# A change to a kernel

A Trainium2 kernel in raw Bass. Each change is traced through the code before it is run; then its result is given, and at the end why.

## The inputs

From the reference program:

~~~python
D_MODEL = 1024
BATCH = 1
SEQ = 512
DEPTH = 2
GRID_W = 64
Q_BLOCK = 128
RET_CHUNK = 128
NORM_EPS = 1e-6
DIFF_HEADS = 4
DIFF_HEAD_DIM = 64
DIFF_V_DIM = 2 * DIFF_HEAD_DIM
DIFF_WIDTH = DIFF_HEADS * DIFF_V_DIM
PARTIAL_ROT_DIM = DIFF_HEAD_DIM // 4
PARTIAL_ROPE_THETA = 500000.0
RET_HEADS = 4
RET_KEY_DIM = 128
RET_VAL_DIM = 128
RET_WIDTH = RET_HEADS * RET_VAL_DIM
RET_ROPE_THETA = 10000.0
GQA_Q_HEADS = 8
GQA_KV_HEADS = 2
GQA_GROUP = GQA_Q_HEADS // GQA_KV_HEADS
GQA_HEAD_DIM = 64
GQA_WIDTH = GQA_Q_HEADS * GQA_HEAD_DIM
AXIAL_DIM = GQA_HEAD_DIM // 2
AXIAL_ROPE_THETA = 10000.0
N_BRANCHES = 3
BRANCH_WIDTH = 512
D_FF = 4 * D_MODEL
IN_COLS = 7424
CTX_LEN = 256
D_MIX = D_MODEL
F_GROUPS = 4
F_GROUP_DIM = 64
F_WIDTH = F_GROUPS * F_GROUP_DIM
MLA_HEADS = 8
QK_NOPE_DIM = 64
QK_ROPE_DIM = 32
V_HEAD_DIM = 64
MLA_WIDTH = MLA_HEADS * V_HEAD_DIM
Q_LORA_RANK = 256
KV_LORA_RANK = 128
CONV_WIDTH = D_MIX - F_WIDTH - MLA_WIDTH
CONV_KERNEL = 31
N_MOD = 6
EPS = 1e-6
def setup_inputs(seed=0):
    out = dict(first_inputs(seed))
    for name, value in second_inputs(seed + 1).items():
        if name != "x":
            out[name + "_2"] = value
    return out
def setup_inputs(seed=0):
    import zlib
    import numpy as np
    out = dict(_drawn_inputs(seed))
    spreads = {}
    factors = {'diff_q_norm': 5.298,
     'diff_k_norm': 5.998,
     'diff_subln': 5.267,
     'ret_group_norm': 7.385,
     'gqa_q_norm': 8.0,
     'gqa_k_norm': 8.0,
     'ctx_2': 8.0,
     'c_ctx_2': 3.646,
     'b_mod_2': 5.203,
     'norm1_g_2': 8.0,
     'q_norm_g_2': 8.0,
     'w_uq_2': 3.764,
     'kv_norm_g_2': 8.0,
     'b_dw_2': 33.455,
     'conv_ln_g_2': 8.0,
     'conv_ln_b_2': 39.998,
     'norm2_g_2': 3.433}
    for name, (base, spread) in spreads.items():
        noise = np.random.default_rng([zlib.crc32(name.encode()), seed]).standard_normal(out[name].shape)
        drawn = base * np.exp(spread * noise) if base else spread * noise
        out[name] = __import__('jax').numpy.asarray(drawn.astype(out[name].dtype))
    for name, factor in factors.items():
        out[name] = (out[name] * factor).astype(out[name].dtype)
    return out
~~~

## The kernel

This version passes the check below. Parts that the changes do not touch are left out, as marked.

~~~python
import math
from contextlib import ExitStack
import numpy as np
import concourse.bass as bass
from concourse import mybir
F32 = mybir.dt.float32
F32R = mybir.dt.float32r
ACT = mybir.ActivationFunctionType
ALU = mybir.AluOpType
AX = mybir.AxisListType
P = 128
SEQ = 512
CTX = 256
ALL = SEQ + CTX
D = 1024
KT = D // P
DEPTH = 2
# ... lines 18 to 26 left out
QUARTERS = 4
RAW = 4
# ... lines 29 to 41 left out
MOD_COLS = 6 * KT
# ... lines 43 to 48 left out
class Step:
    def __init__(self, name, width=0, aux=None, branch=None, chunk=None, column=None, columns=None, d=None, dst=None,
                 gain=None, gate_reuse=None, h=None, hd=None, head=None, index=None, jt=None, kind=None, last=None,
                 layer=None, maps=None, n=None, norm=None, pair=None, part=None, qt=None, root=None, rope=None,
                 scale=None, score=None, slot=None, sq=None, t=None, table=None, tap=None, tile=None, tiles=None,
                 use=None, v=None, what=None):
        self.name, self.width = name, width
        self.aux, self.branch, self.chunk, self.column, self.columns, self.d = aux, branch, chunk, column, columns, d
        self.dst, self.gain, self.gate_reuse, self.h, self.hd, self.head = dst, gain, gate_reuse, h, hd, head
        self.index, self.jt, self.kind, self.last, self.layer, self.maps = index, jt, kind, last, layer, maps
        self.n, self.norm, self.pair, self.part, self.qt, self.root = n, norm, pair, part, qt, root
        self.rope, self.scale, self.score, self.slot, self.sq, self.t = rope, scale, score, slot, sq, t
# ... lines 61 to 66 stand in the diff
def head_schedule(layer, num):
    events, ends = [], []
    def put(at, name, **more):
        s = Step(name, **more)
        events.append((at, len(events), s))
        return s
# ... lines 73 to 92 left out
    def value(end, kind, hd=None):
# ... lines 94 to 119 left out
        for dst, column, name in (("q", DIFF_Q, "diff_q_norm"), ("k", DIFF_K, "diff_k_norm")):
# ... lines 121 to 126 left out
        for dst, column, scale in (("q", RET_Q, 1.0), ("k", RET_K, P ** -0.5)):
# ... lines 128 to 132 left out
    for n, (kind, part) in enumerate(order):
# ... lines 134 to 154 left out
    for h, places in enumerate(starts):
        at = places[0]
        made = put(at - 3, "decay", h=h, layer=layer, hd=rets[h])
        put(at - 2.4, "decay_exp", head=made)
        for t in range(4):
            unit = put(places[t], "ret_score", jt=t, hd=rets[h], head=made)
            put(places[t] + 0.3, "ret_weigh", score=unit)
# ... lines 162 to 170 stand in the diff
            branch = put(at, "branch", n=n, pair=pair)
            for t in range(2):
                put(at + PARTS * (t + 1), "gate", n=n, index=i, pair=pair, t=t, d=2 * pair + t, head=branch)
            at += 3 * PARTS
    return [s for _, _, s in sorted(events, key=lambda e: e[:2])]
def number_steps(order, num, last):
    for s in order:
        name = s.name
        if name == "part" and s.index == 0:
            s.head.chunk, s.head.tile = num["chunk"](), num["tile"]()
        elif name == "project":
# ... lines 182 to 185 left out
            if s.use == "value":
                s.earlier_turn, last["value_tile"] = last["value_turn"], s.tile
# ... lines 188 to 195 stand in the diff
            s.rope.root = num["root"]()
        elif name == "head_scale":
# ... lines 198 to 206 left out
            s.turn, s.tile = num["turn"](), last["value_tile"]
# ... lines 208 to 268 left out
            s.chunk, s.tile = num["chunk"](), num["tile"]()
# ... lines 270 to 285 left out
    width = SEQ if last else ALL
# ... lines 287 to 289 left out
    def chunk(use, column, slot=0):
# ... lines 291 to 346 left out
def number_mixer(order, num, mark):
    for s in order:
# ... lines 349 to 355 left out
        if s.name == "in":
            s.chunk = num["chunk"]()
            mark[s.use, s.slot] = s.tile
            if s.use == "conv_gate":
                s.conv, s.conv_tile = num["conv_in"](), mark["conv", s.slot]
# ... lines 361 to 366 stand in the diff
        elif s.name == "head_query":
            s.ropes = num["mla_rope"].n
            mark["query"] = s.tile
        elif s.name == "head_key":
            mark["key", s.h] = s.tile
# ... lines 372 to 412 left out
        num = self.num = {k: Seq() for k in (
            "max head chunk tile rope sq value swish aux root normed rot turn decay unit pair w attend final_sq "
            "conv_in conv_done conv_normed ring y key_rope mla_rope mla_peak mla_log mla_row mla_turned mla_att mla_out mid "
            "rank_normed "
            "gqa mean split final gate norm norm_tile mlp_tile residual x_turn").split()}
        last = {"value_turn": -1, "swish_tile": -1, "final": -1}
        self.layers = []
        for layer in range(DEPTH):
# ... lines 421 to 431 left out
        self.first_chunks, self.first_tiles = num["chunk"].n, self.context_tile
        mark, self.second = {}, []
        for layer in range(DEPTH):
# ... lines 435 to 446 left out
        for parts, after in ((self.layers, None), (self.second, self.final)):
# ... lines 448 to 455 left out
                    chunk=n["chunk"].n, tile=n["tile"].n, norm=n["norm"]())
# ... lines 457 to 492 left out
    for half in range(2):
# ... lines 494 to 504 left out
def build(nc, a, out):
    plan = Plan()
    ctx = ExitStack()
    with ctx:
        def sb(name, shape, dt=F32, scope=ctx):
            return scope.enter_context(nc.sbuf_tensor(name, shape, dt))
        def sem(name):
            return ctx.enter_context(nc.semaphore(name))
        whi = sb("whi", [P, RAW, 1024], F32R)
# ... lines 514 to 516 left out
        wlo = sb("wlo", [P, RAW, 1024], F32R)
        ident = sb("ident", [P, P])
        par = sb("par", [P, P])
        decays = sb("decays", [P, DEPTH * 2 * RET_HEADS])
        neg_lam = sb("neg_lam", [P, DEPTH])
        par_mod = sb("par_mod", [P, 2 * MOD_COLS])
# ... lines 523 to 529 stand in the diff
        uhi = sb("uhi", [P, KT, SEQ], F32R, one_scope)
        ulo = sb("ulo", [P, KT, SEQ], F32R, one_scope)
        turn = ExitStack()
# ... lines 533 to 564 left out
        turned = sb("turned", [P, 2, SEQ], scope=head_scope)
# ... lines 566 to 576 left out
        merge_scope = ExitStack()
        ghi = sb("ghi", [P, KT, SEQ], F32R, merge_scope)
        glo = sb("glo", [P, KT, SEQ], F32R, merge_scope)
        sb("place_of_fsq", [P, SEQ], scope=merge_scope)
# ... lines 581 to 586 stand in the diff
        sb("place_of_y0", [P, 4 * ALL], scope=turn)
        zf = sb("zf", [P, 2, ALL], scope=turn)
        pq2 = sb("pq2", [P, 2, 512], scope=turn)
# ... lines 590 to 597 left out
        yhi = sb("yhi", [P, KT, ALL], F32R)
        ylo = sb("ylo", [P, KT, ALL], F32R)
        sb("end_of_cacc", [P, 2 * (CONV_OUT - ALL)])
        turn = ExitStack()
# ... lines 602 to 604 left out
        turn = ExitStack()
# ... lines 606 to 610 left out
        turn = ExitStack()
# ... lines 612 to 631 left out
        k2 = sb("k2", [P, 2, ALL])
# ... lines 633 to 636 left out
        ps = ctx.enter_context(nc.psum_tensor("ps", [P, 8, 512], F32))
        AUX, SCORE, TURN, ATT = 2, 4, 6, 7
        TURNED, OUT = 4, 6
        raw_in = [sem(f"raw_in{r}") for r in range(RAW)]
        w_hi, w_split, chunk_done = sem("w_hi"), sem("w_split"), sem("chunk_done")
        half_in = sem("half_in")
        x_in, param_in, const_in, out_done = sem("x_in"), sem("param_in"), sem("const_in"), sem("out_done")
        pool_const, x_turned, h_in, par_turned, par_ready = (
            sem("pool_const"), sem("x_turned"), sem("h_in"), sem("par_turned"), sem("par_ready"))
        small_sums, small_exp, small_done = sem("small_sums"), sem("small_exp"), sem("small_done")
        bank_evac = [sem(f"bank_evac{b}") for b in range(2)]
        aux_free = [sem(f"aux_free{b}") for b in range(2)]
        score_free = [sem(f"score_free{b}") for b in range(2)]
        turn_evac, att_free = sem("turn_evac"), sem("att_free")
        sq_ready, sq_used, rstd_ready, qn_ready = sem("sq_ready"), sem("sq_used"), sem("rstd_ready"), sem("qn_ready")
        rot_done, rope_done, turn_done, score_done = sem("rot_done"), sem("rope_done"), sem("turn_done"), sem("score_done")
        max_ready, weights_ready, attended = sem("max_ready"), sem("weights_ready"), sem("attended")
        swish_ready, decay_sum, decay_ready = sem("swish_ready"), sem("decay_sum"), sem("decay_ready")
        fsq_ready, fsq_used, mean_done, gqa_hi = sem("fsq_ready"), sem("fsq_used"), sem("mean_done"), sem("gqa_hi")
        v_ready, hi_ready, lo_ready = sem("v_ready"), sem("hi_ready"), sem("lo_ready")
        pe_passed = sem("pe_passed")
        m_square = sem("m_square")
        norm_summed = sem("norm_summed")
        root_uses = {}
# ... lines 661 to 668 stand in the diff
            sem("mla_column"), sem("mla_turned"), sem("mla_attended"), sem("mla_att_free"))
        turned_free = [sem(f"turned_free{b}") for b in range(2)]
        second_const = sem("second_const")
        rank_normed, conv_zero, conv_sig, conv_in = (
            sem("rank_normed"), sem("conv_zero"), sem("conv_sig"), sem("conv_in"))
        conv_summed, conv_sq, conv_y, conv_gate, conv_out = (
            sem("conv_summed"), sem("conv_sq"), sem("conv_y"), sem("conv_gate"), sem("conv_out"))
        key_rope, hh_turned = sem("key_rope"), sem("hh_turned")
        block = ctx.enter_context(nc.Block())
        def bank_wait(eng, sems, n):
            if n >= 2:
                eng.wait_ge(sems[n % 2], n // 2)
        def bank_done(eng, sems, n):
            eng.wait_ge(sems[n % 2], n // 2 + 1)
# ... lines 683 to 685 left out
        def ring(n):
            return ps[:, 2 * (n % 2):2 * (n % 2) + 2, :].rearrange("p b c -> p (b c)")
        mid = ps[:, 4:6, :].rearrange("p b c -> p (b c)")
        def pieces(width, first=0):
            return [(lo, min(lo + 512, width)) for lo in range(first, width, 512)]
        @block.sync
        def _(sp):
# ... lines 693 to 710 left out
            for l in range(DEPTH):
                for i, name in enumerate(("ret_decay_fwd", "ret_decay_bwd")):
                    at = (2 * l + i) * RET_HEADS
                    sp.dma_start(drow[0:1, at:at + RET_HEADS], a[name][l:l + 1]).then_inc(param_in, 16)
                    n += 1
            assert n == PARAM_DMAS
            def slot(chunk):
                if chunk >= RAW:
                    sp.wait_ge(chunk_done, chunk - RAW + 1)
                return chunk % RAW
            def column_chunk(chunk, w, column):
# ... lines 722 to 728 stand in the diff
                        with sp.Fori(0, KT // RAW) as i:
                            for n in range(RAW):
                                j = RAW * i + n
                                at = first + KT * half + n
                                r = at % RAW
                                sp.wait_ge(chunk_done, 2 * KT * q + RAW * i + (at - RAW + 1))
                                if half == 0:
                                    src = w1[:, :, bass.ds(P * KT * q + P * j, P)]
                                else:
# ... lines 738 to 743 stand in the diff
                def half_chunk(chunk, dst, first, second):
                    nonlocal halves
                    r = slot(chunk)
                    view = dst(wraw[:, r, :])
                    sp.dma_start(view[0], first).then_inc(half_in, 16)
                    halves += 1
# ... lines 750 to 758 stand in the diff
                            half_chunk(whole.chunk, lambda x: [
                                x.rearrange("p (k two c) -> p k two c", two=2, c=64)[:, :, i] for i in range(2)],
                                w[:, :, at:at + 64], w[:, :, at + 256:at + 320])
                        else:
                            column_chunk(whole.chunk, a["w_in"][l], whole.columns)
                    elif step.name == "branch":
# ... lines 765 to 769 left out
                        else:
                            r = slot(step.chunk)
                            sp.dma_start(wraw[:, r, :].rearrange("p (k c) -> p k c", c=2 * P),
                                         w.rearrange("(k p) c -> p k c", p=P)).then_inc(raw_in[r], 16)
                    elif step.name == "gate":
# ... lines 775 to 781 stand in the diff
            sp.wait_ge(chunk_done, plan.first_chunks)
            for b in range(2):
                bank_done(sp, bank_evac, plan.first_tiles - 2 + b)
            sp.dma_start(crow[:, :, :], a["ctx_2"][0].rearrange("(t p) d -> p t d", p=P)).then_inc(second_in, 16)
# ... lines 786 to 789 left out
            sp.dma_start(mats2[:, :, :], a["mats2"].rearrange("m p c -> p m c")).then_inc(second_in, 16)
            sp.dma_start(dft_features[:, :], a["dft_features"]).then_inc(second_in, 16)
            sp.dma_start(mla_ropes[:, :, :], a["mla_ropes"].rearrange("m p c -> p m c")).then_inc(second_in, 16)
            for s in plan.second:
                l = s.layer
                if l:
                    before = plan.second[l - 1]
                    sp.wait_ge(chunk_done, before.out.chunk + 1)
                sp.dma_start(wuq[:, :, :], a["w_uq_2"][l].rearrange("(k p) c -> p k c", p=P)).then_inc(static_in, 16)
                sp.dma_start(wukv[:, :, :], a["w_ukv_2"][l].rearrange("p (h c) -> p h c", c=P)).then_inc(static_in, 16)
# ... lines 800 to 809 left out
                sp.wait_ge(chunk_done, last_in + 1)
                for i in range(2):
                    sp.dma_start(dft[:, i], a["dft_positions"][i].rearrange("(k p) c -> p k c", p=P)).then_inc(dft_in, 16)
# ... lines 813 to 815 left out
            sp.wait_ge(y_ready, KT)
            sp.dma_start(out[0].rearrange("(t p) d -> p t d", p=P), yrow[:, :, :]).then_inc(out_done, 16)
            sp.wait_ge(out_done, 16)
        @block.gpsimd
        def _(pool):
            pool.memset(ones_row[:, :], 1.0).then_inc(pool_const, 1)
            pool.memset(ident[:, :], 0.0).then_inc(pool_const, 1)
            pool.wait_ge(pool_const, 2)
            pool.affine_select(out=ident[:, :], in_=ident[:, :], compare_op=ALU.not_equal, fill=1.0, base=0,
                               pattern=[[-1, P]], channel_multiplier=1).then_inc(pool_const, 1)
            pool.wait_ge(pool_const, 3)
# ... lines 827 to 832 stand in the diff
        @block.tensor
        def _(pe):
            def chunk_product(bank, slot, width, tile, x_hi, x_lo, ks, part=None, split=None, ready=None):
                whs = whi[:, slot].rearrange("p (k c) -> p k c", c=width)[:, :, tile * P:(tile + 1) * P]
                wls = wlo[:, slot].rearrange("p (k c) -> p k c", c=width)[:, :, tile * P:(tile + 1) * P]
                n = len(ks)
                for i, k in enumerate(ks):
                    if part is not None and i not in part:
                        continue
                    if split is not None:
                        pe.wait_ge(lo_ready, split + k + 1)
                    if ready is not None and k in ready:
                        pe.wait_ge(*ready[k])
# ... lines 846 to 858 left out
            pe.transpose(ps[:, TURN, 0:P], prow[:, :], ident[:, :]).then_inc(par_turned, 1)
            pe.matmul(ps[:, SCORE, 0:16], ones_row[:, :], drow[:, :], start=True, stop=True).then_inc(par_turned, 1)
            pe.wait_ge(const_in, 16 * CONST_DMAS)
            pe.wait_ge(small_sums, 1)
            pe.matmul(ps[:, SCORE + 1, 0:4], mats[:, 4, :], small[:, 16:20], start=True, stop=True)\
                .then_inc(par_turned, 1)
            def norm(n):
                pe.wait_ge(sq_used, n.sq + n.tiles)
# ... lines 867 to 872 stand in the diff
                    if step.name in ("part", "project"):
                        whole, i = (step.head, step.index) if step.name == "part" else (step, PARTS - 1)
                        if i == 0:
                            pe.wait_ge(w_split, whole.chunk + 1)
                            bank_wait(pe, bank_evac, whole.tile)
                        last = chunk_product(ps[:, whole.tile % 2], whole.chunk % RAW, P, 0, uhi, ulo, range(KT),
                                             range(KT * i // PARTS, KT * (i + 1) // PARTS),
# ... lines 880 to 897 stand in the diff
                        bank_wait(pe, aux_free, r.sum_aux)
                        pe.matmul(ps[:, AUX + r.sum_aux % 2], mats[:, 3, :], sq[:, r.sq % 2], start=True, stop=True)\
                            .then_inc(sq_used, 1)
                    elif step.name == "rotate":
# ... lines 902 to 906 left out
                        bank_wait(pe, aux_free, r.rot_aux)
# ... lines 908 to 975 left out
                    elif step.name == "gate":
                        pe.wait_ge(w_split, step.chunk + 1)
                        bank_wait(pe, bank_evac, step.tile)
                        chunk_product(ps[:, step.tile % 2], step.chunk % RAW, P, 0, uhi, ulo, range(KT))\
                            .then_inc(chunk_done, 1)
                with pe.Fori(0, KT // RAW) as i:
                    for b in range(RAW):
                        chunk, tile = s.out.chunk + b, s.out.tile + b
                        pe.wait_ge(w_split, RAW * i + (chunk + 1))
                        pe.wait_ge(bank_evac[tile % 2], RAW // 2 * i + tile // 2)
                        chunk_product(ps[:, tile % 2], chunk % RAW, P, 0, ghi, glo, range(KT),
                                      split=s.heads_split_end - KT if b == 0 else None).then_inc(chunk_done, 1)
                norm(s.norm2)
                with pe.Fori(0, QUARTERS) as q:
                    for half in range(2):
                        made = {k: (m_lo, KT * q + (s.mlp.tile_m + max(k, 5) + 3)) for k in (0, 6, 7)}
                        x_hi, x_lo = (mhi, mlo) if half else (uhi, ulo)
                        with pe.Fori(0, KT // RAW) as i:
                            for b in range(RAW):
                                chunk, tile = s.mlp.chunk + KT * half + b, s.mlp.tile + KT * half + b
                                pe.wait_ge(w_split, 2 * KT * q + RAW * i + (chunk + 1))
                                pe.wait_ge(bank_evac[tile % 2], KT * q + RAW // 2 * i + tile // 2)
# ... lines 998 to 1014 stand in the diff
                bank_done(pe, bank_evac, plan.first_tiles - 2 + b)
            pe.wait_ge(second_in, 16 * SECOND_DMAS)
            for i in range(2):
                bank_wait(pe, bank_evac, plan.context_tile + i)
# ... lines 1019 to 1026 left out
            pe.transpose(mid[:, P:P + 124], prow2[0:124, 1, :], ident[0:124, 0:124]).then_inc(mid_done, 1)
# ... lines 1028 to 1033 left out
            for s in plan.second:
# ... lines 1035 to 1037 left out
                for step in s.mixer:
# ... lines 1039 to 1124 left out
                    elif name == "mla_peak":
# ... lines 1126 to 1129 left out
                        bank_wait(pe, bank_evac, step.tile)
# ... lines 1131 to 1141 left out
                    elif name == "mla_row":
                        pe.wait_ge(mla_column, step.log + 1)
                        bank_wait(pe, bank_evac, step.tile)
                        for t in range(step.width // P):
                            last = pe.matmul(ring(step.tile)[0:CSUM + 1, P * t:P * (t + 1)], columns[:, t:t + CSUM + 1],
                                             ident[:, :], start=True, stop=True)
                        last.then_inc(ring_done, 1)
# ... lines 1149 to 1155 stand in the diff
                            last = pe.matmul(bank, k2[0:QK + 1, step.h % 2, at:at + P], q2[0:QK + 1, step.h % 3, 0:SEQ],
                                             start=True, stop=True)
# ... lines 1158 to 1163 left out
                    elif name == "mla_attend":
                        k = step.index
                        if k == 0:
                            pe.wait_ge(mla_att_free, step.outs)
# ... lines 1168 to 1188 left out
                    elif name == "conv_norm":
                        pe.wait_ge(conv_sq, step.conv + 1)
                        bank_wait(pe, bank_evac, step.tile)
# ... lines 1192 to 1196 left out
                    elif name == "conv_map":
                        pe.wait_ge(conv_out, s.layer + 1)
                        bank_wait(pe, bank_evac, step.tile)
                        for lo, hi in pieces(step.width):
                            for k in range(2):
# ... lines 1202 to 1216 stand in the diff
                        made = {k: (m_lo, KT * q + (s.mlp.tile_m + max(k, 5) + 3)) for k in (0, 6, 7)}
                        x_hi, x_lo = (yhi, ylo) if half else (u2hi, u2lo)
                        with pe.Fori(0, KT // RAW) as i:
                            for b in range(RAW):
                                chunk, tile = s.mlp.chunk + KT * half + b, s.mlp.tile + KT * half + b
                                pe.wait_ge(w_split, 2 * KT * q + RAW * i + (chunk + 1))
                                pe.wait_ge(bank_evac[tile % 2], KT * q + RAW // 2 * i + tile // 2)
                                wide_chunk_product(ring(tile), chunk % RAW, x_hi, x_lo, s.width,
                                                   s.norm2.v if half == b == 0 else None,
                                                   made if half and b == 0 else None).then_inc(chunk_done, 1)
            wide_norm(plan.final)
            for j in range(KT):
                pe.wait_ge(v_ready, plan.final.v + j + 1)
                n = plan.final_tile + j
                if j < 2:
                    bank_wait(pe, bank_evac, n)
# ... lines 1233 to 1239 left out
        def _(act):
# ... lines 1241 to 1247 left out
            for k in range(KT):
                act.wait_ge(x_turned, k + 1)
                act.activation(h[:, k, :], ps[:, k % 2, :], ACT.Copy).then_inc(h_in, 1)
            act.wait_ge(par_turned, 2)
            act.activation(par[:, :], ps[:, TURN, 0:P], ACT.Copy).then_inc(par_ready, 1)
            act.activation(small[:, 0:16], ps[:, SCORE, 0:16], ACT.Exp).then_inc(small_exp, 1)
            act.wait_ge(par_turned, 3)
            act.activation(small[:, 20:24], ps[:, SCORE + 1, 0:4], ACT.Exp).then_inc(small_exp, 1)
# ... lines 1256 to 1263 stand in the diff
                act.activation(whi[:, r], wraw[:, r], ACT.Copy).then_inc(w_hi, 1)
            def hi_after(chunk):
# ... lines 1266 to 1316 left out
            for s in plan.layers:
                norm(s.norm1)
                for step in s.heads:
                    if step.name == "project":
                        act.wait_ge(chunk_done, step.chunk + 1)
# ... lines 1322 to 1331 left out
                        elif step.use == "value":
                            if step.earlier_turn >= 0:
                                act.wait_ge(turn_done, step.earlier_turn + 1)
                            act.activation(vT[:, :], bank, ACT.Copy).then_inc(bank_evac[step.tile % 2], 1)
                        else:
                            if step.earlier_tile >= 0:
# ... lines 1338 to 1344 stand in the diff
                        r = step.rope
                        act.wait_ge(sq_used, r.sq + 1)
                        root_of(r.root, r.sum_aux, 64, NORM_EPS, (qn_ready, r.norm + 1))
                    elif step.name == "value_turned":
# ... lines 1349 to 1352 left out
                        act.activation(gv[:, :, :] if s_.hd is None else vb[:, s_.hd % 2],
                                       ps[:, TURN].rearrange("p (t e) -> p t e", t=4), ACT.Copy).then_inc(turn_evac, 1)
# ... lines 1355 to 1627 left out
        def _(dve):
            dve.sem_inc(m_lo, 2)
            links = [0]
            def link(ins):
                links[0] += 1
                ins.then_inc(dve_linked, 1)
                dve.wait_ge(dve_linked, links[0])
# ... lines 1635 to 1650 left out
            for l in range(DEPTH):
                init = 0.8 - 0.6 * math.exp(-0.3 * l)
                c = par[:, ROW["diff_subln"] + l:ROW["diff_subln"] + l + 1]
                link(dve.tensor_scalar(c, c, 1.0 - init, None, ALU.mult))
                link(dve.scalar_tensor_tensor(neg_lam[:, l:l + 1], small[:, 21 + 2 * l:22 + 2 * l], -init,
# ... lines 1656 to 1665 stand in the diff
                dve.tensor_tensor(wlo[:, r], wraw[:, r], whi[:, r].bitcast(F32), ALU.subtract).then_inc(w_split, 1)
            def lo_before(chunk):
                if chunk + LO_AHEAD < plan.chunks:
                    weight_lo(chunk + LO_AHEAD)
# ... lines 1670 to 1673 left out
            def rest(n, dst, hi, v=None):
                dve.wait_ge(hi_ready, n + 1)
                dve.tensor_tensor(dst, vst[:, n % 2] if v is None else v, hi.bitcast(F32), ALU.subtract).then_inc(lo_ready, 1)
# ... lines 1677 to 1692 left out
            def norm(n, gain):
                inverse_root(n.root)
                for j in range(n.tiles):
                    buffer_wait(dve, lo_ready, n.v + j)
                    dve.scalar_tensor_tensor(vst[:, (n.v + j) % 2], h[:, j], par[:, gain + j:gain + j + 1],
                                             root[:, n.root % 2], ALU.mult, ALU.mult).then_inc(v_ready, 1)
# ... lines 1699 to 1705 left out
            for s in plan.layers:
                l = s.layer
                norm(s.norm1, ROW["attn_norm"] + KT * l)
                for step in s.heads:
                    if step.name == "part" and step.index == 0:
                        lo_before(step.head.chunk)
                    elif step.name == "project" and step.use == "swish":
# ... lines 1713 to 1724 stand in the diff
                        bank_done(dve, bank_evac, r.tile)
                        dve.scalar_tensor_tensor(rawb[:, r.n % 2], rawb[:, r.n % 2], par[:, r.gain:r.gain + 1],
                                                 root[:, r.root % 2], ALU.mult, ALU.mult).then_inc(qn_ready, 1)
# ... lines 1728 to 1819 left out
                    elif step.name == "gate":
# ... lines 1821 to 1829 left out
                        elif step.index == 2:
                            buffer_wait(dve, lo_ready, step.v)
# ... lines 1832 to 1835 left out
                with dve.Fori(0, KT // RAW) as i:
                    for b in range(RAW):
                        weight_lo(s.out.chunk + b + LO_AHEAD, i)
                        dve.wait_ge(chunk_done, RAW * i + (s.out.chunk + b + 1))
# ... lines 1840 to 1845 stand in the diff
                        for b in range(RAW):
                            weight_lo(s.mlp.chunk + b + LO_AHEAD, turn + i)
                            dve.wait_ge(m_hi, KT * q + RAW * i + (s.mlp.tile_m + b + 1))
# ... lines 1849 to 1854 stand in the diff
                            weight_lo(s.mlp.chunk + KT + b + LO_AHEAD, turn + i)
                            dve.wait_ge(chunk_done, 2 * KT * q + RAW * i + (s.mlp.chunk + KT + b + 1))
# ... lines 1857 to 1862 stand in the diff
            dve.wait_ge(mid_evac, plan.param_mid + 1)
            for b in range(2):
                bank_done(dve, bank_evac, plan.first_tiles - 2 + b)
            for l in range(DEPTH):
# ... lines 1867 to 1906 left out
            for s in plan.second:
# ... lines 1908 to 1910 left out
                for step in s.mixer:
# ... lines 1912 to 1982 left out
                    elif name == "tap":
# ... lines 1984 to 1992 left out
                        else:
                            dve.wait_ge(dve_linked, last_tap)
                            ins = dve.scalar_tensor_tensor(total, x, g, total, ALU.mult, ALU.add)
# ... lines 1996 to 2082 left out
~~~

## The check

Each version is built for the chip and then run in the instruction-level simulator with its race detector on. The run must end, and the outputs must be finite and agree with the reference within bounds. A version can fail by a data race, a semaphore race, a deadlock, NaN or inf, wrong values, a read of memory that it has not written, or a refusal by the build. The simulator fills memory that was never written with NaN and refuses most reads of bytes that still belong to an earlier tile. The race detector takes semaphore waits and drains, with what follows from them, as order. Queue order serves between TensorE's matmuls and transposes, except in the row-tile case below; on another engine it does not order a compute instruction's write after an earlier compute instruction's read, whatever the distance. It also counts as data races, when nothing orders them, two engines on one PSUM bank and 32-partition quadrant, reads included; two matmuls from different row tiles of one tiling mode into one bank and quadrant; and two Pool instructions in which different Q7 cores both read or both write the same 16 partitions, the cores being counted from each operand's start partition. A wait on an engine's compute instruction covers its earlier compute instructions. Most reads of SBUF or PSUM bytes last written under another tensor's name are refused, padding included.

## Change 1, to the kernel above

~~~diff
--- before.py
+++ after.py
@@ -61,6 +61,7 @@
         self.table, self.tap, self.tile, self.tiles, self.use, self.v = table, tap, tile, tiles, use, v
         self.what = what
 UNIT_START, UNIT_SPACE = 18, 2.85
+MOD_GROUP = 3
 BRANCH_TILES = {"diff": (0, 1, 2, 3), "ret": (11, 8, 9, 10), "gqa": (4, 5, 6, 7)}
 BRANCH_KINDS = "diff", "ret", "gqa"
 RET_UNITS, RET_SCORES = (25, 30), (119.5, 134)
@@ -162,9 +163,6 @@
         att = put(at + 6.5, "attend", hd=rets[h], kind="ret", h=h, layer=layer)
         put(at + 6.9, "attended", head=att)
         finish(at + 6.5, att, "ret", h)
-    for i, end in enumerate(ends):
-        for c in range(MOD_COLS * i // len(ends), MOD_COLS * (i + 1) // len(ends)):
-            put(end - 0.9, "mod", layer=layer, column=c)
     at = ends[-1]
     for pair in range(KT // 2):
         for i, n in enumerate((0, 2, 1)):
@@ -188,8 +186,6 @@
             if s.use == "swish":
                 s.swish, s.earlier_tile = num["swish"](), last["swish_tile"]
                 last["swish_tile"] = s.tile
-        elif name == "mod":
-            s.chunk, s.tile = num["chunk"](), num["tile"]()
         elif name == "head_norm":
             s.rope.sum_aux = num["aux"]()
         elif name == "head_root":
@@ -361,6 +357,8 @@
                 s.keys = num["key_rope"].n
         elif s.name in ("fourier_map", "conv_map"):
             s.y = num["y"]()
+            if s.name == "conv_map":
+                mark[s.name, s.t] = s.tile
         elif s.name == "key_rotate":
             s.source, s.conv = mark["kr", 0], num["conv_in"].n
             s.key_rope, s.turned = num["key_rope"](), num["mla_turned"].n
@@ -523,7 +521,7 @@
         par_dw = sb("par_dw", [P, DEPTH * TAPS * 2])
         mod = sb("mod", [P, DEPTH, MOD_COLS, 2])
         silu = sb("silu", [P, KT, 2])
-        silu_parts = sb("silu_parts", [P, KT, 4], F32R)
+        silu_parts = sb("silu_parts", [P, KT, 32])
         one_scope = ExitStack()
         h = sb("h", [P, KT, SEQ], scope=one_scope)
         mats = sb("mats", [P, 5, P], scope=one_scope)
@@ -581,6 +579,8 @@
         sgm = sb("sgm", [P, 2, SEQ], scope=merge_scope)
         acc = sb("acc", [P, 2, SEQ], scope=merge_scope)
         mst = sb("mst", [P, 2, SEQ], scope=merge_scope)
+        mod_raw = sb("mod_raw", [P, MOD_GROUP, KT, P], scope=merge_scope)
+        mod_rows = sb("mod_rows", [P, MOD_GROUP * P], scope=merge_scope)
         merge_scope.close()
         one_scope.close()
         turn = ExitStack()
@@ -661,8 +661,9 @@
         m_hi, m_lo, act_passed, dve_linked = sem("m_hi"), sem("m_lo"), sem("act_passed"), sem("dve_linked")
         y_ready = sem("y_ready")
         second_in, static_in, dft_in = sem("second_in"), sem("static_in"), sem("dft_in")
-        silu_sig_ready, silu_made, silu_hi, silu_ready = (
-            sem("silu_sig_ready"), sem("silu_made"), sem("silu_hi"), sem("silu_ready"))
+        silu_sig_ready, silu_ready = sem("silu_sig_ready"), sem("silu_ready")
+        mod_in = [sem(f"mod_in{b}") for b in range(MOD_GROUP)]
+        mod_made, mod_kept, mod_turned = sem("mod_made"), sem("mod_kept"), sem("mod_turned")
         hh_in, ring_done, mid_done, mid_evac = sem("hh_in"), sem("ring_done"), sem("mid_done"), sem("mid_evac")
         y_hi, mla_rope, mla_max, mla_log = sem("y_hi"), sem("mla_rope"), sem("mla_max"), sem("mla_log")
         mla_column, mla_turned, mla_attended, mla_att_free = (
@@ -722,7 +723,7 @@
                 r = slot(chunk)
                 sp.dma_start(wraw[:, r, :].rearrange("p (k c) -> p k c", c=P),
                              w[:, column:column + P].rearrange("(k p) c -> p k c", p=P)).then_inc(raw_in[r], 16)
-            def mlp_chunks(first, w_in, w_out):
+            def mlp_chunks(first, w_in, w_out, w_mod=None):
                 w1 = w_in.rearrange("(k p) c -> p k c", p=P)
                 with sp.Fori(0, QUARTERS) as q:
                     for half in range(2):
@@ -738,6 +739,10 @@
                                     src = w_out[bass.ds(D * q, D), bass.ds(P * j, P)].rearrange("(k p) c -> p k c", p=P)
                                 sp.dma_start(wraw[:, r, :].rearrange("p (k c) -> p k c", c=P), src)\
                                   .then_inc(raw_in[r], 16)
+                                if w_mod is not None and n:
+                                    c = P * MOD_GROUP * (2 * KT // RAW * q + i) + P * (MOD_GROUP * KT // RAW * half + n - 1)
+                                    sp.dma_start(mod_raw[:, n - 1], w_mod[:, :, bass.ds(c, P)])\
+                                      .then_inc(mod_in[n - 1], 16)
             halves = 0
             for s in plan.layers:
                 l = s.layer
@@ -750,9 +755,7 @@
                     sp.wait_ge(half_in, 16 * halves)
                     sp.dma_start(view[1], second).then_inc(raw_in[r], 16)
                 for step in s.heads:
-                    if step.name == "mod":
-                        column_chunk(step.chunk, a["w_mod_2"][step.layer], P * step.column)
-                    elif step.name == "part" and step.index == 0:
+                    if step.name == "part" and step.index == 0:
                         whole = step.head
                         if whole.kind == "pair":
                             w, at = a["w_in"][l].rearrange("(k p) c -> p k c", p=P), whole.columns
@@ -775,7 +778,8 @@
                         column_chunk(step.chunk, a["w_in"][l], GATES + D * step.n + P * step.d)
                 for j in range(KT):
                     column_chunk(s.out.chunk + j, a["w_out"][l], P * j)
-                mlp_chunks(s.mlp.chunk, a["w_mlp_in"][l], a["w_mlp_out"][l])
+                mlp_chunks(s.mlp.chunk, a["w_mlp_in"][l], a["w_mlp_out"][l],
+                           a["w_mod_2"][l].rearrange("(k p) c -> p k c", p=P))
             first_in = [step for step in plan.second[0].mixer if step.name == "in"][:HI_AHEAD]
             for step in first_in:
                 column_chunk(step.chunk, a["w_in_2"][0], step.column)
@@ -827,6 +831,7 @@
             pool.wait_ge(chunk_done, plan.first_chunks)
             for b in range(2):
                 bank_done(pool, bank_evac, plan.first_tiles - 2 + b)
+            pool.wait_ge(mod_turned, 2 * KT // RAW * QUARTERS * DEPTH)
             pool.memset(columns[:, :], 0.0).then_inc(second_const, 1)
             pool.wait_ge(second_const, 1)
             pool.memset(k2[QK:QK + 1, :, :], 1.0).then_inc(second_const, 1)
@@ -867,6 +872,21 @@
                 bank_wait(pe, aux_free, n.aux)
                 pe.matmul(ps[:, AUX + n.aux % 2], mats[:, 4, :], root[:, n.root % 2], start=True, stop=True)\
                     .then_inc(norm_summed, 1)
+            def mod_product(b, group):
+                pe.wait_ge(mod_in[b], 16 * group + 16)
+                pe.wait_ge(mod_kept, MOD_GROUP * group + (b + 1))
+                for half in range(2):
+                    for lane in range(4):
+                        k = 4 * half + lane
+                        last = pe.matmul(ps[32 * lane:32 * (lane + 1), SCORE + b, 0:P], silu_parts[:, k, :],
+                                         mod_raw[:, b, k], start=(half == 0), stop=(half == 1))
+                last.then_inc(mod_made, 1)
+            def mod_turn(group):
+                pe.wait_ge(mod_kept, MOD_GROUP * group + 2 * MOD_GROUP)
+                for c in range(MOD_GROUP):
+                    last = pe.transpose(ps[:, ATT, P * c:P * (c + 1)], mod_rows[:, P * c:P * (c + 1)], ident[:, :])
+                last.then_inc(mod_turned, 1)
+            pe.wait_ge(silu_ready, 1)
             for s in plan.layers:
                 norm(s.norm1)
                 for step in s.heads:
@@ -880,18 +900,6 @@
                                              s.norm1.v if whole.chunk == s.norm1.chunk else None)
                         if step.name == "project":
                             last.then_inc(chunk_done, 1)
-                    elif step.name == "mod":
-                        pe.wait_ge(w_split, step.chunk + 1)
-                        pe.wait_ge(silu_ready, 1)
-                        bank_wait(pe, bank_evac, step.tile)
-                        whs = whi[:, step.chunk % RAW].rearrange("p (k c) -> p k c", c=P)
-                        wls = wlo[:, step.chunk % RAW].rearrange("p (k c) -> p k c", c=P)
-                        for k in range(KT):
-                            pe.matmul(ps[:, step.tile % 2, 0:4], whs[:, k], silu_parts[:, k, :], start=(k == 0),
-                                      stop=False)
-                            last = pe.matmul(ps[:, step.tile % 2, 0:4], wls[:, k], silu_parts[:, k, :],
-                                             start=False, stop=(k == KT - 1))
-                        last.then_inc(chunk_done, 1)
                     elif step.name == "head_norm":
                         r = step.rope
                         pe.wait_ge(sq_ready, r.sq + 1)
@@ -998,17 +1006,24 @@
                                 chunk_product(ps[:, tile % 2], chunk % RAW, P, 0, x_hi, x_lo, range(KT),
                                               split=s.norm2.v if half == b == 0 else None,
                                               ready=made if half and b == 0 else None).then_inc(chunk_done, 1)
+                                group = 2 * KT // RAW * q + i + (2 * KT // RAW * QUARTERS * s.layer + KT // RAW * half)
+                                if b < MOD_GROUP:
+                                    mod_product(b, group)
+                                else:
+                                    mod_turn(group)
             def wide_chunk_product(out, slot, x_hi, x_lo, width, split=None, ready=None):
                 whs = whi[:, slot].rearrange("p (k c) -> p k c", c=P)
                 wls = wlo[:, slot].rearrange("p (k c) -> p k c", c=P)
-                for lo, hi in pieces(width):
-                    for k in range(KT):
-                        if split is not None and lo == 0:
-                            pe.wait_ge(lo_ready, split + k + 1)
-                        if ready is not None and lo == 0 and k in ready:
-                            pe.wait_ge(*ready[k])
+                for k in range(KT):
+                    if split is not None:
+                        pe.wait_ge(lo_ready, split + k + 1)
+                    if ready is not None and k in ready:
+                        pe.wait_ge(*ready[k])
+                    for lo, hi in pieces(width):
                         pe.matmul(out[:, lo:hi], whs[:, k], x_hi[:, k, lo:hi], start=(k == 0), stop=False)
+                    for lo, hi in pieces(width):
                         pe.matmul(out[:, lo:hi], whs[:, k], x_lo[:, k, lo:hi], start=False, stop=False)
+                    for lo, hi in pieces(width):
                         last = pe.matmul(out[:, lo:hi], wls[:, k], x_hi[:, k, lo:hi], start=False, stop=(k == KT - 1))
                 return last
             for b in range(2):
@@ -1149,7 +1164,6 @@
                     elif name == "mla_turned":
                         if step.index == 0:
                             bank_done(pe, bank_evac, step.row_tile)
-                        bank_wait(pe, turned_free, step.turned)
                         bank = ps[:, TURNED + step.turned % 2]
                         if step.kind == "main":
                             at = P * step.index
@@ -1202,15 +1216,17 @@
                                 last = pe.matmul(ring(step.tile)[:, lo:hi], wpw[:, k, P * step.t:P * (step.t + 1)],
                                                  cu[:, k, lo:hi], start=(k == 0), stop=(k == 1))
                         last.then_inc(ring_done, 1)
-                for b in range(2):
-                    bank_done(pe, bank_evac, s.mixed_tiles - 2 + b)
-                pe.wait_ge(mla_att_free, s.mixed_outs)
+                made = {5: (mla_att_free, s.mixed_outs)}
+                for t in range(2):
+                    n = s.marks["conv_map", t]
+                    made[6 + t] = (bank_evac[n % 2], n // 2 + 1)
                 with pe.Fori(0, KT // RAW) as i:
                     for b in range(RAW):
                         chunk, tile = s.out.chunk + b, s.out.tile + b
                         pe.wait_ge(w_split, RAW * i + (chunk + 1))
                         pe.wait_ge(bank_evac[tile % 2], RAW // 2 * i + tile // 2)
-                        wide_chunk_product(ring(tile), chunk % RAW, yhi, ylo, s.width).then_inc(chunk_done, 1)
+                        wide_chunk_product(ring(tile), chunk % RAW, yhi, ylo, s.width,
+                                           ready=None if b else made).then_inc(chunk_done, 1)
                 wide_norm(s.norm2)
                 with pe.Fori(0, QUARTERS) as q:
                     for half in range(2):
@@ -1256,8 +1272,6 @@
             act.activation(silu[:, :, :], par[:, ROW["c_2"]:ROW["c_2"] + 2 * KT].rearrange("p (v k) -> p k v", v=2),
                            ACT.Sigmoid).then_inc(silu_sig_ready, 1)
             load_exp_and_log()
-            act.wait_ge(silu_made, 1)
-            act.activation(silu_parts[:, :, 0:2], silu[:, :, :], ACT.Copy).then_inc(silu_hi, 1)
             def weight_hi(chunk, turn=0):
                 r = chunk % RAW
                 act.wait_ge(raw_in[r], 16 * turn + (16 * (chunk // RAW) + 16))
@@ -1338,7 +1352,7 @@
                                 bank_done(act, bank_evac, step.earlier_tile)
                             sigmoid(gateb[:, step.hd % 2], bank).then_inc(swish_ready, 1)
                         hi_after(step.chunk)
-                    elif step.name in ("mod", "branch"):
+                    elif step.name == "branch":
                         hi_after(step.chunk)
                     elif step.name == "head_root":
                         exp_and_log()
@@ -1656,10 +1670,9 @@
                                               small[:, 20 + 2 * l:21 + 2 * l], ALU.add, ALU.subtract))
             dve.wait_ge(silu_sig_ready, 1)
             c = par[:, ROW["c_2"]:ROW["c_2"] + 2 * KT].rearrange("p (v k) -> p k v", v=2)
-            dve.tensor_tensor(silu[:, :, :], silu[:, :, :], c, ALU.mult).then_inc(silu_made, 1)
-            dve.wait_ge(silu_hi, 1)
-            dve.tensor_tensor(silu_parts[:, :, 2:4], silu[:, :, :], silu_parts[:, :, 0:2].bitcast(F32), ALU.subtract)\
-                .then_inc(silu_ready, 1)
+            link(dve.memset(silu_parts[:, :, :], 0.0))
+            dve.tensor_tensor(silu_parts[:, :, 0:2], silu[:, :, :], c, ALU.mult).then_inc(silu_ready, 1)
+            dve.sem_inc(mod_kept, MOD_GROUP)
             def weight_lo(chunk, turn=0):
                 dve.wait_ge(w_hi, RAW * turn + (chunk + 1))
                 r = chunk % RAW
@@ -1713,12 +1726,6 @@
                         dve.wait_ge(swish_ready, step.swish + 1)
                         dve.tensor_tensor(gateb[:, step.hd % 2], gateb[:, step.hd % 2], ps[:, step.tile % 2], ALU.mult)\
                             .then_inc(bank_evac[step.tile % 2], 1)
-                    elif step.name == "mod":
-                        lo_before(step.chunk)
-                        dve.wait_ge(chunk_done, step.chunk + 1)
-                        dve.tensor_reduce(mod[:, step.layer, step.column, :],
-                                          ps[:, step.tile % 2, 0:4].rearrange("p (s v) -> p v s", v=2), axis=AX.X,
-                                          op=ALU.add).then_inc(bank_evac[step.tile % 2], 1)
                     elif step.name == "head_scale":
                         r = step.rope
                         inverse_root(r.root)
@@ -1840,6 +1847,16 @@
                         add_tile(s.out.tile + b, RAW * i + b)
                         sum_square(s.norm2, total, sq, i, b)
                 norm(s.norm2, ROW["mlp_norm"] + KT * l)
+                def mods(b, l, group):
+                    made = 2 * KT // RAW * QUARTERS * l + group
+                    if b < MOD_GROUP:
+                        dve.wait_ge(mod_made, MOD_GROUP * made + (b + 1))
+                        dve.tensor_copy(mod_rows[:, P * b:P * (b + 1)], ps[:, SCORE + b, 0:P]).then_inc(mod_kept, 1)
+                    else:
+                        dve.wait_ge(mod_turned, made + 1)
+                        parts = ps[:, ATT, 0:MOD_GROUP * P].rearrange("p (c s x) -> p c x s", c=MOD_GROUP, x=32)
+                        dve.tensor_reduce(mod[:, l, bass.ds(MOD_GROUP * group, MOD_GROUP), :], parts[:, :, 0:2, :],
+                                          axis=AX.X, op=ALU.add)
                 def quarter(q, n=None):
                     turn = 2 * KT // RAW * q
                     with dve.Fori(0, KT // RAW) as i:
@@ -1849,6 +1866,7 @@
                             dve.tensor_tensor(mlo[:, bass.ds(RAW * i + b, 1), :], mst[:, b % 2:b % 2 + 1],
                                               mhi[:, bass.ds(RAW * i + b, 1), :].bitcast(F32), ALU.subtract)\
                                 .then_inc(m_lo, 1)
+                            mods(b, l, turn + i)
                     total = clear_sum(n, root) if n else None
                     with dve.Fori(0, KT // RAW) as i:
                         for b in range(RAW):
@@ -1857,6 +1875,7 @@
                             add_tile(s.mlp.tile + b, RAW * i + b)
                             if n:
                                 sum_square(n, total, sq, i, b)
+                            mods(b, l, turn + i + KT // RAW)
                 with dve.Fori(0, QUARTERS - 1) as q:
                     quarter(q)
                 quarter(QUARTERS - 1, s.next_norm)
~~~

### Trace

1. The diff in order.
- `MOD_GROUP = 3`; "mod" steps, their chunks and tiles go; conv_map marks its tile.
- `silu_parts` becomes fp32 [P,8,32]; `mod_raw` (12288 B) and `mod_rows` (1536 B) join merge_scope; semaphores `mod_in[3]`, `mod_made`, `mod_kept`, `mod_turned` appear.
- SP loads three w_mod blocks per four MLP chunks.
- Pool gains a `mod_turned` wait.
- PE gains `mod_product` (banks 4, 5, 6), `mod_turn` (bank 7) and a `silu_ready` wait. `wide_chunk_product` is reordered, the `turned_free` wait goes, and the output waits become `made`.
- ACT loses the high split of silu.
- DVE zeroes and fills `silu_parts`, seeds `mod_kept`, and gains `mods`.

2. Numbering. KT = 8, RAW = 4, MOD_COLS = 48. Each layer loses 48 chunks and 48 tiles. Both counts are multiples of 4, so slots and tile parity stay for the steps after a layer's heads. ACT's `hi_after` and DVE's `lo_before` lose the same steps together, so both split streams still step on the same chunks.

3. Is every column loaded once? c = 128·(3·(4q+i) + 6·half + n−1), which is column 3·(4q+i+2·half)+n−1. First trip: columns 0, 1, 2. Middle (q=1, half=1, i=0): group 6, columns 18 to 20. Last (q=3, half=1, i=1): group 15, columns 45 to 47. PE's group is the same plus 16·layer, and DVE's `turn + i` and `turn + i + 2` match. Coverage is exact.

4. Can the DMA overwrite `mod_raw[:, b]` while PE reads it? SP at n = b+1 first waits `chunk_done` for chunk `at - RAW`, position b+1 of the previous group. PE's order there is product b, `mod_product(b)`, product b+1 with the increment. PE completes matmuls in program order, so the wait covers the reads. Two DMAs on `mod_in[b]` cannot be in flight together either: the next is issued only after PE passed `16 * group + 16`. At layer 1's first group the waited chunk is an output chunk, later than all of layer 0's products.

5. First writer over head memory. SP's first w_mod DMA follows an output product's `chunk_done`, and those waited on `lo_ready` up to `heads_split_end`. All merged heads are behind that. The exact placement lies in left-out lines.

6. `mod_kept`. The seed is 3. Group 0 waits are 1, 2, 3; its turn waits 6, met by three copies. Group 1, b=0 waits 4, the copy of bank 4 in group 0. Group 31 waits 94, 95, 96, and its turn 99 = 3 + 96. `mod_made` waits 3·made+b+1 agree. Copies of group g+1 into `mod_rows` come after DVE's wait `mod_turned >= g+1`, so PE's transposes have read them.

7. Bank 7 is read by the `tensor_reduce`, which carries no increment. Can PE's next transposes meet it? They wait on three later DVE copies, and a wait on an engine's compute instruction covers its earlier compute instructions. After a layer, PE's next attention depends on later DVE work. Closed.

8. Products. Out is 32 partitions by 128 at starts 0, 32, 64, 96; lhsT is [128,32], rhs [128,128], both fp32. K is 128, so all share one row tile; these are column tiles. The Trainium skill's PSUM page says `first_mm` clears only the bank in the written quadrants, so each lane's start at half 0 leaves the others alone, and half 1 adds. All 128 output rows are written, zeros included, since the memset is linked before columns 0:2 are filled. fp32 without a split loses no precision.

9. Turn. The transpose puts mod_rows partition 32s+x at column 128c+32s+x. `(c s x) -> c x s`, x in 0:2, summed over s, gives [P,3,2] for `mod[:, l, 3g:3g+3, :]`. The shapes and sum are right.

10. Deadlock? PE after chunk b=0 waits `mod_in[0]`, issued at SP n=1, which needs only the previous group's chunk. DVE `mods(3)` waits `mod_turned`, which needs copies 0 to 2, earlier in DVE's order. Half 1's `m_lo` waits need DVE past half 0's group, whose turns PE has already issued. `silu_ready` depends on ACT and DVE setup fed by transposes issued above it. No cycle.

11. End of the first part. The last `mod_turn` follows the last `chunk_done` and the last `bank_evac`, so a phase-two writer over `mod_rows` needs more. Pool waits `mod_turned` ≥ 2·8//4·4·2 = 32, correct for `columns`. SP's `crow`, `mats2` and following DMAs have no such wait; whether any covers `mod_rows` rests on left-out allocations. `mod_raw` is already covered by the last `chunk_done`.

12. The last reduce of `mod[:, 1, 45:48]` is followed by DVE's `bank_done`, whose increments precede it. The reader `for l in range(DEPTH)` is left out. A linked layer-0 instruction would cover the reduce; the printed lines do not settle this.

13. Reordered wide product: pieces [0,512) and [512,768) lie in separate banks, each starting at k=0 and stopping at k=7. Sums keep their terms, and the inc is on the final matmul.

14. Output waits. y tiles are 0,1 Fourier, 2..5 MLA, 6,7 conv. Each attend at index 0 waits `mla_att_free` for earlier outs, so tiles 2..4 are done before the last head; k=5 waits for all outs. Tiles 6 and 7 wait their own conv_map evacuation, n//2+1. Fourier's ring tiles precede later reuse of those banks. The existing bank waits guard the written rings. Where `s.marks` is set is left out; a per-layer copy is needed.

15. `turned_free` removal. The banks are 4 and 5, two turns apart. If attend k stands before turned k+2, its wait on the exponentials covers the bank read. The attend waits and order are left out, so this stays a risk, not a finding.

16. Weighing: no printed line shows a certain fault. The riskiest new access is SP's refill of `mod_raw`, closed by `chunk_done` one position later. Residual risks are a race at the turned banks, at `mod_rows`' successors, or at the last `mod` reduce. The forecast is a pass, with a data race as the main alternative.

Verdict before the run: it passes the check (chance of passing: 72 in 100).

### Result

The version passed the check. It also gave the right result on a Trainium2 chip.

## Why change 1 passed

A near version failed with a data race:

~~~text
RaceCondition: Single-core race (core 0)
WRITE(k2) without proper synchronization with prior op READ(mod_rows) which is PE instruction #8553, but this WRITE is only synchronized with PE instructions through #8552.
Prior Instruction I-7521 :  PE Matmult wait:S[mod_kept]>=R[PE_tmp_7518] out=[dt.float32@ps_set+3584:[[4096, 128], [1, 128]]] in=[dt.float32@ident_set:[[128, 128], [1, 128]], dt.float32@mod_rows_set:[[384, 128], [1, 128]]] start_tensor_calc=True stop_tensor_calc=True is_transpose=True tile_size=(128, 128) tile_position=(0, 0) 
[cut]
~~~

From that version to this one:

~~~diff
--- before.py
+++ after.py
@@ -832,4 +832,5 @@
             for b in range(2):
                 bank_done(pool, bank_evac, plan.first_tiles - 2 + b)
+            pool.wait_ge(mod_turned, 2 * KT // RAW * QUARTERS * DEPTH)
             pool.memset(columns[:, :], 0.0).then_inc(second_const, 1)
             pool.wait_ge(second_const, 1)
~~~

The weak place is the end of the first part. In the last group PE issues the chunk product, whose final matmul increments `chunk_done`, and only then `mod_turn`, which reads `mod_rows`. Pool's older waits, on `chunk_done` and on `bank_done` for both banks, therefore say nothing about those transposes.

`mod_rows` lies in `merge_scope`, which is closed before `k2` is allocated, and the message shows that a write of `k2` meets its bytes. The near version lacked only `pool.wait_ge(mod_turned, 2 * KT // RAW * QUARTERS * DEPTH)`. Its message names a read of `mod_rows` by PE #8553, with output at `ps` + 3584 = 7 · 512, so bank `ATT`, column 0: the first transpose of a turn. The write was ordered only through #8552, which is likely the last matmul of the preceding chunk product.

With the wait, Pool needs 32 increments, and PE makes exactly 4 · 2 · 2 per layer over 2 layers = 32. Each sits on a turn's third transpose, so the last one covers all three reads. The rule comes from the message: a write must be ordered after an earlier read of the same bytes, and of PE's own instructions a wait on a PE matmul or transpose reaches only that one and earlier ones. The version also gave the right result on the chip.

The trace in hindsight. The forecast was right. Step 11 decided it: it saw that `chunk_done` does not cover the last turn and counted Pool's wait as 32. It tied the wait to `columns`; the write in the message is to `k2`.

One statement in step 11 is false: "follows the last chunk_done and the last bank_evac". `mod_turn` needs `mod_kept` at 99, reached at DVE's b = 2, and no wait orders it against the b = 3 evacuation.

Step 16 ranked the `mod_raw` refill riskiest, while the near failure was on `mod_rows`. Steps 5, 11, 12, 14 and 15 rested partly on left-out lines. The simulator's pass settles their doubts for its detector: SP's later DMAs, the last `mod` reduce and the removed `turned_free` wait show no race.

To carry over. When work that reads a scoped buffer is added on PE after the matmul that signals the chunk, check every later writer of those reused bytes, under any tensor name, for order behind that work, such as a wait on its own last increment or on a later PE matmul's, and count the increments.
